# A change to a kernel

A Trainium2 kernel in raw Bass. Each change is traced through the code before it is run; then its result is given, and at the end why.

## The inputs

From the reference program:

~~~python
D_MODEL = 1024
BATCH = 1
SEQ = 256
DEPTH = 1
N_META = 16
GDN_HEADS = 8
GDN_DK = 128
GDN_DV = 128
CONV_WIDTH = 4
CHUNK = 64
ATT_HEADS = 8
ATT_KV_HEADS = 2
ATT_HD = 128
ATT_GROUP = ATT_HEADS // ATT_KV_HEADS
IDX_HEADS = 8
IDX_HD = 64
TOPK_MAX = 256
Q_BLOCK = 128
ROPE_THETA = 10000.0
D_FF = 4 * D_MODEL
EPS = 1e-6
GDN_QK_W = GDN_HEADS * GDN_DK
GDN_V_W = GDN_HEADS * GDN_DV
ATT_Q_W = ATT_HEADS * ATT_HD
ATT_KV_W = ATT_KV_HEADS * ATT_HD
SPLITS = (GDN_QK_W, GDN_QK_W, GDN_V_W, GDN_V_W, GDN_HEADS, GDN_HEADS,
          ATT_Q_W, ATT_KV_W, ATT_KV_W, IDX_HEADS * IDX_HD, IDX_HD, IDX_HEADS,
          D_MODEL, D_MODEL)
N_IN = sum(SPLITS)
DEPTH_2 = 2
N_A_LAYERS = DEPTH_2 // 2
N_B_LAYERS = DEPTH_2 - N_A_LAYERS
RET_HEADS = 4
RET_QK_DIM = D_MODEL // RET_HEADS
RET_V_DIM = 2 * RET_QK_DIM
RET_CHUNK = 128
DIFF_HEAD_DIM = 64
DIFF_HEADS = D_MODEL // (2 * DIFF_HEAD_DIM)
D_FF_2 = ((8 * D_MODEL // 3 + 127) // 128) * 128
CONV_WIDTH_2 = 3
ROPE_BASE = 10000.0
def setup_inputs(seed=0):
    out = dict(first_inputs(seed))
    for name, value in second_inputs(seed + 1).items():
        if name != "x":
            out[name + "_2"] = value
    return out
def setup_inputs(seed=0):
    import zlib
    import numpy as np
    out = dict(_drawn_inputs(seed))
    spreads = {}
    factors = {'post_mlp_norm': 2.693,
     'a_norm_post_2': 4.49,
     'kv_norm_2': 5.011,
     'b_norm_pre_2': 7.735,
     'b_norm_post_2': 63.671,
     'b_subln_2': 58.531,
     'ffn_norm_pre_2': 2.99,
     'ffn_norm_post_2': 4.402,
     'ffn_conv_b_2': 3.004}
    for name, (base, spread) in spreads.items():
        noise = np.random.default_rng([zlib.crc32(name.encode()), seed]).standard_normal(out[name].shape)
        drawn = base * np.exp(spread * noise) if base else spread * noise
        out[name] = __import__('jax').numpy.asarray(drawn.astype(out[name].dtype))
    for name, factor in factors.items():
        out[name] = (out[name] * factor).astype(out[name].dtype)
    return out
~~~

## The kernel

This version passes the check below. Parts that the changes do not touch are left out, as marked.

~~~python
import math
from contextlib import ExitStack
import numpy as np
import concourse.bass as bass
from concourse import mybir
F32 = mybir.dt.float32
F32R = mybir.dt.float32r
ALU = mybir.AluOpType
ACT = mybir.ActivationFunctionType
AX = mybir.AxisListType
P = 128
D = 1024
KT = D // P
NCOL = 256
META = 16
QLO = META - 4
SEQ = 256
T1 = META + SEQ
# ... lines 19 to 29 left out
STREAM = [("small", 1), ("qkv", 12), ("iq", 2), ("av", 1), ("ak", 1), ("aq", 4), ("gb", 4), ("z", 4),
# ... lines 31 to 42 left out
          ("alog", 8), ("dtb", 8), ("lam", 256)]
PCOL = {}
_at = 0
for _name, _count in PARAMS:
    PCOL[_name] = _at
# ... lines 48 to 55 stand in the diff
for _name, _count in CONST1:
    CCOL[_name] = _at
    _at += _count
NC1 = _at
_at = 0
for _name, _count in CONST2:
    CCOL[_name] = _at
    _at += _count
NC2 = _at
# ... lines 65 to 72 stand in the diff
             ("gate", 1), ("hi", 1), ("lo", 1), ("product", 1), ("squares", 1), ("root", 0), ("finish", 0),
             ("gate", 2), ("turn", 0), ("low", 0), ("hi", 2), ("lo", 2),
             ("gate", 3), ("finish", 1), ("hi", 3), ("lo", 3), ("product", 2), ("squares", 2),
             ("gate", 4), ("turn", 1), ("low", 1), ("hi", 4), ("lo", 4),
             ("gate", 5), ("hi", 5), ("lo", 5), ("product", 3), ("squares", 3), ("root", 2), ("finish", 2),
             ("gate", 6), ("turn", 2), ("low", 2), ("hi", 6), ("lo", 6), ("gate", 7), ("finish", 3), ("hi", 7), ("lo", 7)]
DIFF = [("dv", 0), ("dv", 1), ("dk", 0), ("dq", 0), ("dk", 1), ("dq", 1), ("dk", 2), ("dq", 2), ("dk", 3), ("dq", 3),
        ("dv", 2), ("dv", 3)]
STEP_SLOTS = ("iq", "av", "ak", "aq")
GATE_SLOTS = [(name, j) for name in ("gb", "z", "ga") for j in range(4)]
CHUNKS = [(META, P), (META + P, P), (0, META)]
# ... lines 84 to 86 left out
    def link(self, ins):
        ins.then_inc(self.sem, 1)
        self.n = self.n + 1
        self.eng.wait_ge(self.sem, self.n)
def slots(eng, name, step, body=4, chain=None, links=0, lead=0):
# ... lines 92 to 96 left out
        before = chain.n if chain else 0
# ... lines 98 to 106 left out
def program(nc, stream, params, const1, const2, x_in, x_tok, gains, y_out):
    ctx = ExitStack()
    with ctx:
# ... lines 110 to 112 left out
        def at(name, off, shape, dt=F32):
            return nc.alloc_sbuf_tensor_at(name, shape, dt, offset=base + off)
# ... lines 115 to 130 left out
        bcg = nxt("bcg", [P, 2, 17])
# ... lines 132 to 151 left out
        knorm, kroot, kgain, kgrow = (par[:, spare + 17 * n:spare + 17 * n + 17] for n in range(4))
        kmeta = par[0:META, spare + 68:spare + 76]
# ... lines 154 to 159 left out
        B = HB + 8704
# ... lines 161 to 163 left out
        aq = at("aq", B + 43520, [P, 8, SEQ])
        ak = at("ak", B + 51712, [P, 2, T1])
        av = at("av", B + 53888, [P, 3, NCOL])
        iq = at("iq", B + 56960, [P, 4, SEQ])
        ik = at("ik", B + 61056, [P, T1])
        ctmp = at("ctmp", B + 62144, [P, 2, 2, T1])
        lms = (at("lm", B + 62144, [P, 8, T1]), at("lm_b", HB, [P, 8, T1]))
        ibs = (at("ibias", B + 70848, [P, T1]), at("ibias_b", B + 112640, [P, T1]))
# ... lines 172 to 177 stand in the diff
        shi = at("shi", B + 43520, [P, 8, SEQ], F32R)
        slo = at("slo", B + 51712, [P, 8, SEQ], F32R)
        m1 = at("m1", B + 92672, [P, 8, SEQ])
        yo = at("yo", B + 101376, [P, 8, SEQ])
# ... lines 182 to 191 left out
        DEAD = PC + 4 * CCOL["cosa"]
# ... lines 193 to 207 left out
        on = at("on", B + 109568, [P, 2, 8, P])
# ... lines 209 to 266 left out
        AUX = [ctx.enter_context(nc.psum_tensor(f"aux{n}", [P, 512], F32)) for n in range(4)]
        def sem(name):
            return ctx.enter_context(nc.semaphore(name))
# ... lines 270 to 288 left out
        def S(name):
            if name not in named:
                named[name] = sem(name)
            return named[name]
        filled = [0] * 4
        USE = {}
        def use(bank, *names):
            for name in names:
                filled[bank] += 1
                USE[name] = (bank, filled[bank])
        def fill(name):
            bank, n = USE[name]
            if n > 1:
                nc.tensor.wait_ge(aux_free[bank], n - 1)
            return AUX[bank]
        def is_full(ins, name):
            ins.then_inc(aux_full[USE[name][0]], 1)
        def full(eng, name):
            bank, n = USE[name]
            eng.wait_ge(aux_full[bank], n)
            return AUX[bank]
        def is_free(ins, name):
            ins.then_inc(aux_free[USE[name][0]], 1)
# ... lines 312 to 315 left out
        def cst(name, rows=P, t=c1, lo=0, n=None):
            a = CCOL[name] + lo
            width = dict(CONST1 + CONST2)[name] - lo if n is None else n
            return t[0:rows, a:a + width]
        ident = cst("ident")
        use(2, "norm_mix")
        use(3, "small_t")
        turn_at = [0]
        def use_next(*names):
# ... lines 325 to 341 stand in the diff
            for hh in range(H1):
                use(hh % 2, f"tr{t}_{hh}")
                if hh % 4 == 3:
                    use(2 + hh // 4, f"pv{t}_{hh // 4}")
# ... lines 346 to 358 left out
        def use_pair(bank, name):
            for g in range(2):
                use(bank + g, f"{name}_{g}")
        for bank, name in ((0, "vt0_0"), (1, "kt0_0"), (2, "vt1_0"), (3, "kt1_0"), (0, "vt1_1"), (1, "kt1_1"),
                           (2, "gb0_0"), (3, "gb1_0"), (0, "gb1_1"), (1, "kk0_0"), (2, "kk1_0"), (3, "qk1_0"),
                           (0, "kk1_1"), (1, "qk1_1")):
            use(bank, name)
        for k in range(3):
            use(k, f"spread1_{k}")
        use_pair(2, "first_x1")
        use_pair(0, "x1_4")
        use(0, "v0_0")
# ... lines 371 to 403 left out
        for hh in range(4):
            use(hh, f"rs{hh}")
        for hh in range(4):
# ... lines 407 to 444 left out
        def mm3(out, s0, kt, cols, hi, lo, start, stop, swap=False):
# ... lines 446 to 453 left out
        def feature_slot(s0, pair, hi, lo, ready=None, t0=0):
# ... lines 455 to 482 left out
        def token_slot(s0, out, hi, lo, cols, m, t0):
            for kt in range(KT):
                ins = mm3(out, s0, kt, cols, hi[:, kt, t0:t0 + m], lo[:, kt, t0:t0 + m], kt == 0, kt == KT - 1,
                          swap=True)
# ... lines 487 to 499 left out
        pair_first = {}
# ... lines 501 to 516 left out
        def pe_layer(name, hi, lo, body=4, lead=0, ready=None, pre=None):
# ... lines 518 to 533 left out
            def step(s0, it, j):
# ... lines 535 to 543 left out
                else:
                    feature_slot(s0, u0 % 2, hi, lo, ready=ready if j == 0 else None,
                                 t0=QLO if name == "qkv" and j < 4 else 0).then_inc(slot_done, 1)
# ... lines 547 to 555 left out
        def pe_post_layer(pe, name, hi, lo, ready, kts, count, behind=None, pre=None):
# ... lines 557 to 590 left out
        def turn(pre, kt, c):
# ... lines 592 to 626 left out
        def bc(a, n):
            return a.unsqueeze(1).to_broadcast([a.shape[0], n, a.shape[1]])
# ... lines 629 to 635 left out
        def pair_done(eng, u):
            eng.wait_ge(pair_free[u % 2], u // 2 + 1)
# ... lines 638 to 678 left out
        def pool_body(pool, own):
            pool.wait_ge(S("rope"), 6)
            pool_low(pool, FIRST["gb"], FIRST["gb"] + 1)
            pool.wait_ge(S("rope"), 9)
# ... lines 683 to 766 left out
        def act_layer_out(act, own, name, pre=None):
# ... lines 768 to 796 left out
        def act_body(act, own):
# ... lines 798 to 813 left out
            def conv(s0, it, j):
# ... lines 815 to 818 left out
                for t in range(2):
                    col = (2 * j + t) * 4 + 3 + it * 32
                    t0 = QLO if j < 4 else 0
# ... lines 822 to 826 left out
                nc.scalar.activation(qkv[:, bass.ds(2 * j + 8 * it, 2), t0:T1], ctmp[:, u0 % 2, :, t0:T1], ACT.Silu)\
# ... lines 828 to 848 left out
        def act_attend(act, own):
# ... lines 850 to 852 left out
            is_free(nc.scalar.copy(small[0:META, 2, :], b[0:META, 64:88]), "small_t")
            def squares(w, dst, t0):
                nc.scalar.activation(dst[:, :, t0:T1], qkv[:, 8 * w:8 * w + 8, t0:T1], ACT.Square).then_inc(S("l2sq"), 1)
            squares(1, sqk, 0)
            def decay():
                after(act, "small_t")
                nc.scalar.activation(bg[:, :, 0:8], small[:, :, 0:8], ACT.Sigmoid)
                nc.scalar.activation(aexp[:], pcol("alog", 0, 8), ACT.Exp)
                act.wait_ge(S("g_arg"), 1)
# ... lines 862 to 867 stand in the diff
                if name == "av":
# ... lines 869 to 877 stand in the diff
                W = META + P + t * P
                for hh in range(4 * half, 4 * half + 4):
                    b = full(act, f"idx{t}_{hh}")
                    n = t * H1 + hh
                    if n >= 4:
                        act.wait_ge(S("relu_used"), n - 3)
                    is_free(nc.scalar.activation(irelu[:, hh % 4, 0:W], b[:, 0:W], ACT.Relu), f"idx{t}_{hh}")
            for step in PROJECT:
                if step[0] == "idx":
                    relus(step[1], step[2])
                    if step[2] == 0:
                        load_hi(FIRST[("av", "ak")[step[1]]] + 3, 0)
                elif step[0] == "avt":
                    act.wait_ge(S("pad"), 1)
                    b = full(act, "avt0")
# ... lines 893 to 905 stand in the diff
                    if step == ("iq", 1):
                        decay()
            gates = {"gb": gbs, "z": zs, "ga": gas}
            def gate_out(n, func=ACT.Copy):
                name, j = GATE_SLOTS[n]
                dst = gates[name]
                s, u = FIRST[name] + j, pair_first[name] + j
                act.wait_ge(slot_done, s + 1)
                nc.scalar.activation(dst[:, 2 * j:2 * j + 2], PS[u % 2][:, :, META:T1], func)\
                    .then_inc(pair_free[u % 2], 1)
                load_hi(s + 3, 0)
            def exponentials(t):
                W = META + P + t * P
# ... lines 919 to 925 left out
            after(act, "cum")
# ... lines 927 to 989 left out
        def turned_used(eng, t, hh):
            if hh >= 2 or t:
                t0, done = (t, hh - 2) if hh >= 2 else (t - 1, hh + 6)
                if done % 4 == 3:
                    full(eng, f"pv{t0}_{done // 4}")
                else:
                    eng.wait_ge(S("pv_mm"), pv_count(t0, done))
# ... lines 997 to 1005 left out
        def act_gdn(act, own):
# ... lines 1007 to 1040 left out
            nc.scalar.activation(gas[:, 6:8], PS[u % 2][:, :, META:T1], ACT.Sigmoid).then_inc(pair_free[u % 2], 1)
# ... lines 1042 to 1072 left out
            nc.scalar.activation(gss[:], gss[:], ACT.Sqrt, scale=1.0 / P).then_inc(S("ngroot"), 1)
# ... lines 1074 to 1080 left out
        def act_second(act, own):
# ... lines 1082 to 1138 left out
            def exponentials(n):
                for t in (1, 0):
                    W = P + t * P
# ... lines 1142 to 1264 left out
        def dve_layer_out(dve, own, name, pre=None):
# ... lines 1266 to 1269 left out
            def residual(c, lo, hi):
                nc.vector.scalar_tensor_tensor(ht[:, c, lo:hi], yt[:, c, lo:hi], rc[:, c:c + 1], ht[:, c, lo:hi],
                                               ALU.mult, ALU.add).then_inc(S("h_" + tag), 1)
# ... lines 1273 to 1363 left out
        def dve_body(dve, own):
# ... lines 1365 to 1367 left out
            pair_done(dve, 0)
# ... lines 1369 to 1371 left out
            def conv(s0, it, j):
                u0 = pair_first["qkv"] + j
                dve.wait_ge(S("conv_tap"), j + 1 + 4 * it)
                t0 = QLO if j < 4 else 0
                for tap in (2, 1, 0):
                    sh = 3 - tap
                    for t in range(2):
                        col = (2 * j + t) * 4 + tap + it * 32
                        ins = nc.vector.scalar_tensor_tensor(
                            ctmp[:, u0 % 2, t, t0 + sh:T1], PS[u0 % 2][:, t, t0:T1 - sh], pdyn("conv", col),
                            ctmp[:, u0 % 2, t, t0 + sh:T1], ALU.mult, ALU.add)
# ... lines 1383 to 1386 left out
            slots(dve, "qkv", conv, chain=own, links=2, lead=4)
            dve.wait_ge(c1_in, 16)
            dve.wait_ge(S("conv_silu"), 12)
            todo = list(rotations())
# ... lines 1391 to 1396 stand in the diff
                after(dve, name)
                own.link(nc.vector.tensor_tensor(x, x, bc(cst(c, lo=t0, n=W), n), ALU.mult))
                nc.vector.tensor_tensor(x, x, ctmp[:, 0, 0:n, 0:W], ALU.add).then_inc(S("rope"), 1)
                dve.wait_ge(S("rope"), step + 1)
            def scores(t, half):
                W = META + P + t * P
                for hh in range(4 * half, 4 * half + 4):
                    after(dve, f"idx{t}_{hh}")
# ... lines 1405 to 1408 left out
                    if hh == 0:
                        ins = nc.vector.scalar_tensor_tensor(iscore[:, 0:W], irelu[:, hh % 4, 0:W], w,
                                                             cst("past", lo=t * T1, n=W), ALU.mult, ALU.add)
                    else:
                        ins = nc.vector.scalar_tensor_tensor(iscore[:, 0:W], irelu[:, hh % 4, 0:W], w, iscore[:, 0:W],
                                                             ALU.mult, ALU.add)
                    ins.then_inc(S("relu_used"), 1)
            def top_bias(t, between=None):
                W = META + P + t * P
                past = cst("past", lo=t * T1, n=W)
                ibias = ibs[t]
                dve.wait_ge(S("relu_used"), t * H1 + H1)
                for n in range(ROUNDS):
                    if between and n == ROUNDS - 1:
                        between()
                    own.link(nc.vector.max(top8[:], iscore[:, 0:W]))
                    own.link(nc.vector.match_replace(iscore[:, 0:W], top8[:], iscore[:, 0:W], TAKEN))
                own.link(nc.vector.scalar_tensor_tensor(ibias[:, 0:W], iscore[:, 0:W], TAKEN, eps[:, 2:3].to_broadcast([P, W]),
                                                        ALU.is_equal, ALU.mult))
                own.link(nc.vector.scalar_tensor_tensor(ibias[:, 0:W], ibias[:, 0:W], -BIG, past, ALU.add, ALU.add))
            def decay_argument():
                after(dve, "small_t")
                nc.vector.tensor_tensor(gtmp[:, 0], small[:, :, 8:16], bc(pcol("dtb", 0, 8), 3), ALU.add)\
# ... lines 1432 to 1440 left out
            def decay_meta():
                b = full(dve, "sel")
                is_free(nc.vector.tensor_tensor(gtmp[:, 1], wide(b[:, 0:24], 8), bc(cst("head"), 3), ALU.mult), "sel")
                after(dve, "sel")
                nc.vector.tensor_reduce(bcg[:, :, 16:17], gtmp[:, 1, 0:2], AX.X, ALU.add)
                nc.vector.tensor_reduce(knorm[:, 16:17].unsqueeze(2), gtmp[:, 1, 2:3], AX.X, ALU.add).then_inc(S("bcg"), 1)
                dve.wait_ge(S("bcg"), 1)
                own.link(nc.vector.reciprocal(kgain, knorm))
                nc.vector.tensor_tensor(kgain, kgain, bcg[:, 0], ALU.mult).then_inc(S("kgain"), 1)
            def key_norms():
                b = full(dve, "l2t")
                nc.vector.tensor_scalar(kmeta, b[0:META, 40:48], EPS, None, ALU.add)
                nc.vector.tensor_scalar(gqn[:], wide(b[:, 0:32], 16)[:, :, 0:8], EPS, P * P * EPS, ALU.add, ALU.mult)
                is_free(nc.vector.tensor_scalar(knorm[:, 0:16].rearrange("p (c n) -> p c n", n=8),
                                                wide(b[:, 0:32], 16)[:, :, 8:16], EPS, None, ALU.add), "l2t")
            def decay_sums():
                b = full(dve, "cum")
# ... lines 1458 to 1460 left out
                is_free(nc.vector.tensor_tensor(ktsc[:, 8:9], b[:, 28:29], gcum[:, 16:17], ALU.subtract), "cum")
# ... lines 1462 to 1465 left out
            for step in PROJECT:
                if step == ("iq", 0):
                    load_lo(FIRST["ak"], 0)
                elif step[0] == "rot":
# ... lines 1470 to 1472 left out
                elif step[0] == "idx":
                    scores(step[1], step[2])
                elif step[0] == "l2t":
                    key_norms()
# ... lines 1477 to 1483 stand in the diff
            for t in range(2):
                W = META + P + t * P
                lm = lms[t]
                for hh in range(H1):
                    b = full(dve, f"log{t}_{hh}")
                    is_free(nc.vector.scalar_tensor_tensor(lm[:, hh, 0:W], b[:, 0:W], ATT_SCALE, ibs[t][:, 0:W],
                                                           ALU.mult, ALU.add), f"log{t}_{hh}")
# ... lines 1491 to 1494 left out
            for t in range(2):
                W = META + P + t * P
# ... lines 1497 to 1505 left out
            for t in range(2):
                for hh in range(1, H1, 2):
# ... lines 1508 to 1514 left out
                    is_free(nc.vector.tensor_copy(pT[0:META, 1, 2], b[0:META, 2 * P:3 * P]), f"tr{t}_{hh}")
            after(dve, "pv1_1")
            nc.vector.tensor_copy(mkv[:, 0].rearrange("p (h c) -> p h c", c=META), qkv[:, 8:16, 0:META])
            nc.vector.tensor_copy(mkv[:, 1].rearrange("p (h c) -> p h c", c=META), qkv[:, 16:24, 0:META])\
# ... lines 1519 to 1524 left out
            for j in range(4):
# ... lines 1526 to 1531 left out
                nc.vector.tensor_tensor(merged[:, a], merged[:, a], m1[:, a], ALU.add).then_inc(S("merged"), 1)
# ... lines 1533 to 1555 left out
        def dve_gdn(dve, own):
# ... lines 1557 to 1563 left out
            def tokens(s, g):
                b = full(dve, f"kt{s}_{g}")
                dst = ktok if s else kt0
# ... lines 1567 to 1606 left out
                        ins = nc.vector.tensor_tensor(als[a][:, w], ats[a][:, w], bc(cst("levels", n=P), w.stop - w.start),
                                                      ALU.mult)
# ... lines 1609 to 1683 left out
            levels = lambda n: cst("levels", lo=(n - FIRST_LEVEL + 1) * P, n=P)
# ... lines 1685 to 1766 left out
            nc.vector.tensor_tensor(gss[:], gss[:], gqn[:], ALU.add).then_inc(S("ngsum"), 1)
            dve.wait_ge(S("ngroot"), 1)
            own.link(nc.vector.reciprocal(gss[:], gss[:]))
            for g in range(2):
                a = slice(4 * g, 4 * g + 4)
                for s, src in ((1, on[:, 0, a]), (2, wide(AUX[USE[f"o2_{g}"][0]][:], P))):
                    r = gss[:, s - 1, a].unsqueeze(2).to_broadcast([P, 4, P])
                    ins = nc.vector.tensor_tensor(on[:, s - 1, a], src, r, ALU.mult)
# ... lines 1775 to 1790 left out
        def low_after(j):
            load_lo(FIRST["wbd"] + j + 3, 0)
        def rotations():
            yield "rot_ik", ik[:].unsqueeze(1), T1, "cosi", "sini", 0
# ... lines 1795 to 1803 stand in the diff
            after(dve, "rstd_ret")
            nc.vector.tensor_tensor(rcs[:, 0], cst("rcos", t=c2), rstd[:, 0:SEQ], ALU.mult)
            own.link(nc.vector.tensor_tensor(rcs[:, 1], cst("rsin", t=c2), rstd[:, 0:SEQ], ALU.mult))
            cos, sin = rcs[:, 0], rcs[:, 1]
            for name, dst in (("rq", rq), ("rk", rk)):
                for j in range(4):
# ... lines 1810 to 1812 left out
                    nc.vector.tensor_tensor(rt1[:], x, bc(cos, 2), ALU.mult)
                    nc.vector.tensor_tensor(rt2[:], x, bc(sin, 2), ALU.mult).then_inc(pair_free[u % 2], 1)
                    pair_done(dve, u)
                    nc.vector.tensor_tensor(dst[:, 2 * j], rt1[:, 0], rt2[:, 1], ALU.subtract)
                    own.link(nc.vector.tensor_tensor(dst[:, 2 * j + 1], rt1[:, 1], rt2[:, 0], ALU.add))
# ... lines 1818 to 1820 left out
            for hh in range(4):
                b = full(dve, f"rs{hh}")
                dec = cst("decay", t=c2, lo=hh * SEQ, n=SEQ)
                nc.vector.tensor_tensor(rp[:, hh, 0:SEQ], b[:, 0:SEQ], dec, ALU.mult)
                is_free(nc.vector.tensor_tensor(rp[:, hh, SEQ:384], b[:, SEQ:384], dec[:, 0:P], ALU.mult), f"rs{hh}")
            def finish(hh):
# ... lines 1827 to 1830 left out
                for j in (2 * hh, 2 * hh + 1):
                    pair_done(dve, pair_first["rg"] + j)
# ... lines 1833 to 1855 left out
            def project(name, j):
                dst = dk if name == "dk" else dq
# ... lines 1858 to 1862 left out
            def masked(n):
                for t in (1, 0):
                    W = P + t * P
                    past = cst("past2", t=c2, lo=t * SEQ, n=W)
# ... lines 1867 to 1876 left out
            def difference(n, between=()):
# ... lines 1878 to 1881 left out
                for t in range(2):
                    W = P + t * P
# ... lines 1884 to 1889 left out
                for hh in (2 * n, 2 * n + 1):
                    for t in range(2):
                        W = P + t * P
# ... lines 1893 to 1917 left out
            nc.vector.tensor_reduce(lamt[:, 0:2].unsqueeze(2), am[:, 0:2, 0:64], AX.X, ALU.add).then_inc(S("lam"), 1)
# ... lines 1919 to 1997 left out
        def pe_body(pe):
# ... lines 1999 to 2006 left out
            for c, (t0, m) in enumerate(CHUNKS):
                ins = nc.tensor.transpose(b[0:m, 32 * c:32 * c + 24], smf[0:24, t0:t0 + m], ident[0:24, 0:24])
            is_full(ins, "small_t")
            todo = list(rotations())
            def project(name, j):
# ... lines 2012 to 2014 left out
                if name in ("av", "ak"):
# ... lines 2016 to 2019 left out
            def feature_part(s, pair, k0, k1):
                for kt in range(k0, k1):
                    for t in range(2):
                        ins = mm3(PS[pair][:, t, META:T1], s, kt, slice(t * P, t * P + P), xhi[:, kt, META:T1],
                                  xlo[:, kt, META:T1], kt == 0, kt == KT - 1)
                return ins
            def values_turned():
                pair_done(pe, pair_first["av"])
                banks = [fill(f"avt{n}") for n in range(2)]
                for c, (t0, m) in enumerate(CHUNKS):
                    b, o = (banks[0], c * NCOL) if c < 2 else (banks[1], 0)
                    for t in range(2):
                        ins = nc.tensor.transpose(b[0:m, o + t * P:o + t * P + P], avf[:, t, t0:t0 + m], ident)
                    if c:
                        is_full(ins, f"avt{c - 1}")
            def gate_part(n, k0, k1):
                name, j = GATE_SLOTS[n]
                s, u = FIRST[name] + j, pair_first[name] + j
                if k0 == 0:
                    slot_in(s, 0)
                    pair_in(u, 0, 0)
                ins = feature_part(s, u % 2, k0, k1)
                if k1 == KT:
# ... lines 2043 to 2057 stand in the diff
                is_full(ins, name)
            def index_scores(t, half):
                W = META + P + t * P
                pe.wait_ge(S("rope"), 3)
                for hh in range(4 * half, 4 * half + 4):
                    b = fill(f"idx{t}_{hh}")
                    r = slice(64 * (hh % 2), 64 * (hh % 2) + 64)
                    is_full(nc.tensor.matmul(b[:, 0:W], iq[r, hh // 2, t * P:t * P + P], ik[r, 0:W], start=True,
                                             stop=True), f"idx{t}_{hh}")
            def decay_meta():
                pe.wait_ge(S("bg"), 1)
                b = fill("sel")
                nc.tensor.matmul(b[:, 0:16], cst("spread", META), bg[0:META, 2, :], start=True, stop=True)
                after(pe, "l2t")
                is_full(nc.tensor.matmul(b[:, 16:24], cst("spread", META), kmeta, start=True, stop=True), "sel")
            def head_rows():
                after(pe, "l2sum")
                b = fill("l2t")
                for c, (t0, m) in enumerate(CHUNKS):
                    ins = nc.tensor.transpose(b[0:m, 16 * c:16 * c + 16], rhead[0:16, t0:t0 + m], ident[0:16, 0:16])
                is_full(ins, "l2t")
            def decay_sums():
                pe.wait_ge(S("bcg"), 1)
                b = fill("cum")
                g = bcg[:, 1]
                nc.tensor.matmul(b[:, 0:16], cst("upper"), g[:, 0:16], start=True, stop=True)
                nc.tensor.matmul(b[:, 16:17], cst("upper16"), g[:, 16:17], start=True, stop=True)
                nc.tensor.matmul(b[:, 20:28], ones[:], g[:, 0:8], start=True, stop=True)
                is_full(nc.tensor.matmul(b[:, 28:29], cst("ones16"), g[:, 16:17], start=True, stop=True), "cum")
            def logits(t, h0, h1):
                W = META + P + t * P
                for hh in range(h0, h1):
                    b = fill(f"log{t}_{hh}")
                    is_full(nc.tensor.matmul(b[:, 0:W], aq[:, hh, t * P:t * P + P], ak[:, hh // 4, 0:W], start=True,
# ... lines 2092 to 2102 stand in the diff
                    values_turned()
                elif step[0] == "sel":
                    decay_meta()
                elif step[0] == "cum":
# ... lines 2107 to 2115 stand in the diff
            logits(0, 4, 6)
            gate_part(0, 6, 7)
            logits(0, 6, 8)
            gate_part(0, 7, 8)
            for q in range(4):
                logits(1, 2 * q, 2 * q + 2)
                gate_part(1, q, q + 1)
            gate_part(1, 4, 8)
            gate_part(2, 0, 8)
            for t in range(2):
                for hh in range(H1 + 1):
                    if hh % 4 == 0 and hh < H1:
                        pe.wait_ge(S("prob"), 2 * t + hh // 4 + 1)
                    if hh < H1:
                        b = fill(f"tr{t}_{hh}")
                        for c, (t0, m) in enumerate(CHUNKS):
                            if c == 1 and t == 0:
                                continue
                            ins = nc.tensor.transpose(b[0:m, c * P:c * P + P], lms[t][:, hh, t0:t0 + m], ident)
                        is_full(ins, f"tr{t}_{hh}")
                        gate_part(3 + t, hh, hh + 1)
                    if hh:
# ... lines 2138 to 2140 left out
                        b = fill(name) if g % 4 == 0 else AUX[USE[name][0]]
                        cs = [c for c in range(3) if t or c != 1]
                        for c in cs:
                            ins = nc.tensor.matmul(b[:, (g % 4) * P:(g % 4) * P + P],
                                                   av[:, c, (g // 4) * P:(g // 4) * P + P], pT[:, g % 2, c],
                                                   start=c == 0, stop=c == 2)
                        if g % 4 == 3:
                            is_full(ins, name)
# ... lines 2149 to 2186 left out
        def feat(s, base, q):
            if s == 0:
                return mkv[:, base // 8 - 1]
            t0 = META + (s - 1) * P
# ... lines 2191 to 2226 left out
        def pe_gdn(pe):
# ... lines 2228 to 2362 left out
            for n in range(4):
                pe.wait_ge(S("ngon"), n // 2 + 1)
                after(pe, f"o2_{n // 2}")
                b = fill(f"ng{n}")
                for q in range(2):
                    for s in range(2):
# ... lines 2369 to 2382 stand in the diff
            pair_in(u0, it, 2)
            for c in range(2):
                ins = token_slot(s0, PS[u0 % 2][:, c, 0:NCOL], hi, lo, slice(0, NCOL), P, c * P)
            ins.then_inc(slot_done, 1)
        def pe_tokens(pe, name, hi, lo):
            slots(pe, name, lambda s0, it, j: pe_token_slot(name, s0, it, j, hi, lo))
        def pe_second(pe):
# ... lines 2390 to 2395 left out
            for hh in range(4):
                b = fill(f"rs{hh}")
# ... lines 2398 to 2402 left out
                is_full(ins, f"rs{hh}")
            def product(hh):
                after(pe, f"rs{hh}")
                for j in (2 * hh, 2 * hh + 1):
                    pair_done(pe, pair_first["rv" if hh else "ra"] + j - (2 if hh else 0))
                banks = [fill(f"ro{hh}_{t}") for t in range(2)]
                ins = nc.tensor.matmul(banks[0][:], rp[:, hh, 0:P], rv[:, hh, 0], start=True, stop=True)
                is_full(ins, f"ro{hh}_0")
                nc.tensor.matmul(banks[1][:], rp[:, hh, P:SEQ], rv[:, hh, 0], start=True, stop=False)
                ins = nc.tensor.matmul(banks[1][:], rp[:, hh, SEQ:384], rv[:, hh, 1], start=False, stop=True)
                is_full(ins, f"ro{hh}_1")
# ... lines 2414 to 2427 left out
            def project(name, j, halves=(0, 1)):
                i = DIFF.index((name, j))
                s, u = FIRST["dx"] + i, pair_first["dx"] + i
                if 0 in halves:
                    slot_in(s, 0)
                    pair_in(u, 0, 0)
                    if name == "dq":
                        pe.wait_ge(aux_free[USE["turn_diff3"][0]], USE["turn_diff3"][1])
# ... lines 2436 to 2446 left out
            def scores(n):
                for name in ("dk", "dq"):
                    pair_done(pe, pair_first["dx"] + DIFF.index((name, n)))
                for t in (1, 0):
                    W = P + t * P
# ... lines 2452 to 2572 left out
def tiles_of(v):
    return np.ascontiguousarray(v.reshape(-1, P).T)
def slots_of(w):
    k, n = w.shape
    if k % D:
        w = np.concatenate([w, np.zeros((-k % D, n), w.dtype)])
        k = w.shape[0]
    return w.reshape(k // D, KT, P, n // NCOL, NCOL).transpose(3, 0, 2, 1, 4).reshape(-1, P, KT, NCOL)
def halves_of(w):
    w = np.concatenate([w, np.zeros((-w.shape[0] % 512, D), w.dtype)])
    return w.reshape(-1, 4, P, 2, 512).transpose(3, 0, 2, 1, 4).reshape(-1, P, KT, NCOL)
def mixed_of(k, q, v):
    s = {"dk": slots_of(k), "dq": slots_of(q), "dv": slots_of(v)}
    return np.stack([s[name][j] for name, j in DIFF])
def turned_halves_of(w):
    return halves_of(w).reshape(2, 2, P, KT, NCOL).transpose(1, 0, 2, 3, 4).reshape(-1, P, KT, NCOL)
def pairs_of(w):
    g, u = w[:, :FF2].reshape(D, FT2, P), w[:, FF2:].reshape(D, FT2, P)
    return slots_of(np.stack([g, u], 2).reshape(D, 2 * FF2))
def constants():
    f = np.float32
    i = np.arange(P)
    same16 = (i[:, None] // 16) == (i[None, :] // 16)
    up = i[:, None] <= i[None, :]
    c = {"ident": np.eye(P), "window": np.tile(np.arange(32) == 15, (P, 1)), "upper": up, "upper16": up & same16, "ones16": same16,
         "spread": (i[:, None] == i[None, :] % 16), "head": i[:, None] // 16 == np.arange(8)[None, :]}
# ... lines 2599 to 2602 left out
        col = i[None, :] // b
        lev.append(-((col % 2 == 1) & (i[:, None] // b == col - 1)).astype(f))
    c["levels"] = np.concatenate(lev, 1)
    pos = np.arange(T1, dtype=f)
    for tag, dim in (("a", 128), ("i", 64)):
# ... lines 2608 to 2618 stand in the diff
    inv = (f(1.0) / (f(10000.0) ** np.linspace(0.0, 1.0, P, dtype=f))).astype(f)
    ang = inv[:, None] * p2[None, :]
    c["rcos"], c["rsin"] = np.cos(ang), np.sin(ang)
    log_gamma = np.log1p(-np.power(2.0, -5.0 - np.arange(4)))
    rel = p2[None, :] - i[:, None]
    c["decay"] = np.concatenate([np.where(rel >= 0, np.exp(lg * np.maximum(rel, 0)) / 16.0, 0.0) for lg in log_gamma], 1)
    c["past2"] = np.concatenate([np.where(p2[None, :] <= (t * P + i)[:, None], 0.0, -BIG) for t in range(2)], 1)
    return (np.concatenate([np.asarray(c[n], f) for n, _ in CONST1], 1),
            np.concatenate([np.asarray(c[n], f) for n, _ in CONST2], 1))
def laid_out(v):
    w = v["w_in"][0]
    at = np.cumsum([0, 1024, 1024, 1024, 1024, 8, 8, 1024, 256, 256, 512, 64, 8, 1024, 1024])
    gq, gk, gv, gz, gb, ga, aq, ak, av, iq, ik, iw, gate_a, gate_b = (w[:, a:b] for a, b in zip(at[:-1], at[1:]))
    small = np.concatenate([ik, ik, gb, ga, iw, np.zeros((D, NCOL - 152), w.dtype)], 1)
    ain = v["a_w_in_2"][0]
    kv = v["w_kv_2"]
    parts = {"small": small, "qkv": w[:, 0:3072], "iq": iq, "av": av, "ak": ak, "aq": aq, "z": gz, "ga": gate_a,
# ... lines 2636 to 2640 left out
    for name, count in STREAM:
        if name[:2] == "fu":
            s = pairs_of(v["ffn_w_up_2"][int(name[2])])
        elif name == "dx":
            s = mixed_of(kv[:, 0:1024], v["b_w_q_2"][0], kv[:, 1024:2048])
        elif name == "do":
            s = turned_halves_of(parts[name])
        elif name in ("wout", "down", "ro"):
            s = halves_of(parts[name])
        elif name in ("fd0", "fd1"):
# ... lines 2651 to 2655 left out
    cols = {"pre_mix": tiles_of(v["pre_mix_norm"][0]),
# ... lines 2657 to 2661 left out
            "alog": np.tile(v["a_log"][0][None], (P, 1)), "dtb": np.tile(v["dt_bias"][0][None], (P, 1)),
            "lam": np.tile(v["b_lambda_2"][0].reshape(1, 256), (P, 1))}
# ... lines 2664 to 2671 left out
    return {"gains": np.tile(np.stack(post)[:, None], (1, P, 1)),
# ... lines 2673 to 2686 left out
~~~

## The check

Each version is built for the chip and then run in the instruction-level simulator with its race detector on. The run must end, and the outputs must be finite and agree with the reference within bounds. A version can fail by a data race, a semaphore race, a deadlock, NaN or inf, wrong values, a read of memory that it has not written, or a refusal by the build. The simulator fills memory that was never written with NaN and refuses most reads of bytes that still belong to an earlier tile. The race detector takes semaphore waits and drains, with what follows from them, as order. Queue order serves between TensorE's matmuls and transposes, except in the row-tile case below; on another engine it does not order a compute instruction's write after an earlier compute instruction's read, whatever the distance. It also counts as data races, when nothing orders them, two engines on one PSUM bank and 32-partition quadrant, reads included; two matmuls from different row tiles of one tiling mode into one bank and quadrant; and two Pool instructions in which different Q7 cores both read or both write the same 16 partitions, the cores being counted from each operand's start partition. A wait on an engine's compute instruction covers its earlier compute instructions. Most reads of SBUF or PSUM bytes last written under another tensor's name are refused, padding included.

## Change 1, to the kernel above

~~~diff
--- before.py
+++ after.py
@@ -48,8 +48,7 @@
     _at += _count
 NPAR = _at
 CONST1 = [("ident", 128), ("window", 32), ("upper", 128), ("upper16", 128), ("ones16", 128), ("spread", 128), ("head", 8),
-          ("levels", 4 * 128), ("cosa", T1), ("sina", T1), ("cosi", T1), ("sini", T1), ("turna", 128),
-          ("turni", 128), ("past", 2 * T1)]
+          ("levels", 4 * 128), ("cosa", T1), ("sina", T1), ("cosi", T1), ("sini", T1), ("turni", 128), ("past", 2 * T1)]
 CONST2 = [("rcos", SEQ), ("rsin", SEQ), ("decay", 4 * SEQ), ("past2", 2 * SEQ)]
 CCOL = {}
 _at = 0
@@ -65,8 +64,9 @@
 NLEVEL = 7
 FIRST_LEVEL = 4
 BLOCK = 1 << FIRST_LEVEL
-PROJECT = [("rot", 0), ("iq", 0), ("iq", 1), ("rot", 1), ("rot", 2), ("av", 0), ("idx", 0, 0), ("lo", "aq", 0), ("lo", "aq", 1),
-           ("l2", 0), ("idx", 0, 1), ("l2t", 0), ("sel", 0), ("ak", 0), ("avt", 0), ("top", 0), ("cum", 0), ("idx", 1, 0), ("lo", "aq", 2), ("rot", 3), ("rot", 4),
+PROJECT = [("rot", 0), ("iq", 0), ("iq", 1), ("rot", 1), ("rot", 2), ("av", 0), ("idx", 0, 0), ("lo", "aq", 0),
+           ("l2", 0), ("idx", 0, 1), ("lo", "aq", 1), ("l2", 1), ("l2t", 0), ("ak", 0), ("avt", 0), ("top", 0),
+           ("sel", 0), ("idx", 1, 0), ("cum", 0), ("lo", "aq", 2), ("rot", 3), ("rot", 4),
            ("aq", 0), ("idx", 1, 1), ("lo", "aq", 3), ("aq", 1), ("rot", 5), ("top", 1), ("aq", 2), ("rot", 6), ("aq", 3),
            ("rot", 7)]
 RETENTION = [("gate", 0), ("hi", 0), ("lo", 0), ("product", 0), ("squares", 0),
@@ -172,6 +172,8 @@
         iscore = at("iscore", B + 71936, [P, T1])
         iwork = at("iwork", B + 73024, [P, T1])
         irelu = at("irelu", B + 74112, [P, 4, T1])
+        akr = at("akr", B + 67584, [P, 2, T1])
+        aqr = at("aqr", B + 82560, [P, 8, SEQ])
         zs = at("zs", B + 76288, [P, 8, SEQ])
         gas = at("gas", B + 84480, [P, 8, SEQ])
         gbs = at("gbs", B + 92672, [P, 8, SEQ])
@@ -325,17 +327,21 @@
             for name in names:
                 use(turn_at[0] % 4, name)
                 turn_at[0] += 1
-        ROT = ["rot_ik", "rot_iq0", "rot_iq1", "rot_ak0", "rot_ak1"] + [f"rot_aq{n}" for n in range(4)]
+        ROT = ["rot_ik", "rot_iq0", "rot_iq1"]
         for step in PROJECT:
             if step[0] == "rot":
-                use_next(ROT[step[1]])
+                if step[1] < 3:
+                    use_next(ROT[step[1]])
+            elif step[0] == "idx" and step[2]:
+                others = [b for b in range(4) if b != USE[("l2sum", "cum")[step[1]]][0]]
+                for hh in range(4, 8):
+                    use(others[hh % 3], f"idx{step[1]}_{hh}")
             elif step[0] == "idx":
                 use_next(*[f"idx{step[1]}_{hh}" for hh in range(4 * step[2], 4 * step[2] + 4)])
             elif step[0] == "avt":
                 use_next("avt0", "avt1")
-            elif step[0] in ("l2", "l2t", "sel", "cum"):
+            elif step[0] in ("l2t", "sel", "cum") or step == ("l2", 0):
                 use_next({"l2": "l2sum"}.get(step[0], step[0]))
-        use_next(ROT[8])
         for t in range(2):
             use_next(*[f"log{t}_{hh}" for hh in range(H1)])
         for t in range(2):
@@ -862,6 +868,9 @@
                 own.link(nc.scalar.activation(gtmp[:, 1], gtmp[:, 0], ACT.Abs))
                 own.link(nc.scalar.activation(gtmp[:, 1], gtmp[:, 1], ACT.Exp, scale=-1.0))
                 nc.scalar.activation(gtmp[:, 1], gtmp[:, 1], ACT.Ln, bias=ones[:, 0:1]).then_inc(S("g_ln"), 1)
+            def exchange(dst, src, name):
+                for lo in (0, 64):
+                    act.dma_start(dst[lo:lo + 64], src[64 - lo:P - lo]).then_inc(S(name), 16)
             def project_out(name, j):
                 s, u = FIRST[name] + j, pair_first[name] + j
                 act.wait_ge(slot_done, s + 1)
@@ -869,9 +878,14 @@
                     nc.scalar.copy(avf[:], PS[u % 2][:, :, 0:T1]).then_inc(pair_free[u % 2], 1)
                 elif name == "ak":
                     nc.scalar.copy(ak[:], PS[u % 2][:, :, 0:T1]).then_inc(pair_free[u % 2], 1)
+                    pair_done(act, u)
+                    exchange(akr[:], ak[:], "swap_ak")
                 else:
                     dst = iq if name == "iq" else aq
                     nc.scalar.copy(dst[:, 2 * j:2 * j + 2], PS[u % 2][:, :, META:T1]).then_inc(pair_free[u % 2], 1)
+                    if name == "aq":
+                        pair_done(act, u)
+                        exchange(aqr[:, 2 * j:2 * j + 2], aq[:, 2 * j:2 * j + 2], f"swap_aq{j}")
                 if name not in ("av", "ak"):
                     load_hi(s + 3, 0)
             def relus(t, half):
@@ -893,13 +907,13 @@
                     is_free(nc.scalar.copy(av[:, 0:2], wide(b[:], NCOL)), "avt0")
                     b = full(act, "avt1")
                     is_free(nc.scalar.copy(av[0:META, 2], b[0:META, 0:NCOL]), "avt1")
-                elif step[0] == "l2":
+                elif step[0] == "cum":
+                    act.wait_ge(S("bcg"), 1)
+                    own.link(nc.scalar.activation(kroot, knorm, ACT.Sqrt))
+                elif step == ("l2", 1):
                     b = full(act, "l2sum")
                     is_free(nc.scalar.copy(rhead[0:16, 0:T1], b[0:16, 0:T1]), "l2sum")
                 elif step[0] in STEP_SLOTS:
-                    if step[0] == "ak":
-                        act.wait_ge(S("bcg"), 1)
-                        own.link(nc.scalar.activation(kroot, knorm, ACT.Sqrt))
                     project_out(step[0], step[1])
                     if step == ("iq", 0):
                         squares(0, sqq, META)
@@ -1391,6 +1405,13 @@
             def rotate(step):
                 name, x, W, c, sn, t0 = todo[step]
                 n = x.shape[1]
+                if step > 2:
+                    dve.wait_ge(S("swap_ak" if step < 5 else f"swap_aq{step - 5}"), 32)
+                    nc.vector.tensor_tensor(name, name, bc(cst(sn, lo=t0, n=W), n), ALU.mult)
+                    own.link(nc.vector.tensor_tensor(x, x, bc(cst(c, lo=t0, n=W), n), ALU.mult))
+                    nc.vector.tensor_tensor(x, x, name, ALU.add).then_inc(S("rope"), 1)
+                    dve.wait_ge(S("rope"), step + 1)
+                    return
                 b = full(dve, name)
                 is_free(nc.vector.tensor_tensor(ctmp[:, 0, 0:n, 0:W], wide(b[:, 0:n * W], W),
                                                 bc(cst(sn, lo=t0, n=W), n), ALU.mult), name)
@@ -1477,7 +1498,7 @@
                 elif step[0] == "sel":
                     decay_meta()
                 elif step[0] == "top":
-                    top_bias(step[1], between=None if step[1] else decay_sums)
+                    top_bias(step[1], between=decay_sums if step[1] else None)
                 elif step[0] == "lo":
                     low_of(step[1], step[2])
             rotate(8)
@@ -1795,9 +1816,9 @@
             for n in range(2):
                 yield f"rot_iq{n}", iq[:, 2 * n:2 * n + 2], SEQ, "cosi", "sini", META
             for n in range(2):
-                yield f"rot_ak{n}", ak[:, n:n + 1], T1, "cosa", "sina", 0
+                yield akr[:, n:n + 1], ak[:, n:n + 1], T1, "cosa", "sina", 0
             for n in range(4):
-                yield f"rot_aq{n}", aq[:, 2 * n:2 * n + 2], SEQ, "cosa", "sina", META
+                yield aqr[:, 2 * n:2 * n + 2], aq[:, 2 * n:2 * n + 2], SEQ, "cosa", "sina", META
         def dve_second(dve, own):
             dve_idle_layer("ra")
             dve.wait_ge(c2_in, 16)
@@ -2043,15 +2064,11 @@
                     ins.then_inc(slot_done, 1)
             def rotation(step):
                 name, x, W, c, sn, t0 = todo[step]
-                turn = cst("turni" if c == "cosi" else "turna")
+                turn = cst("turni")
                 if name == "rot_ik":
                     pair_done(pe, 0)
-                elif name[:6] == "rot_iq":
+                else:
                     pair_done(pe, pair_first["iq"] + int(name[6:]))
-                elif name[:6] == "rot_ak":
-                    pair_done(pe, pair_first["ak"])
-                else:
-                    pair_done(pe, pair_first["aq"] + int(name[6:]))
                 b = fill(name)
                 for n in range(x.shape[1]):
                     ins = nc.tensor.matmul(b[:, n * W:n * W + W], turn, x[:, n], start=True, stop=True)
@@ -2092,11 +2109,12 @@
                                              stop=True), f"log{t}_{hh}")
             for step in PROJECT:
                 if step[0] == "rot":
-                    rotation(step[1])
+                    if step[1] < 3:
+                        rotation(step[1])
                 elif step[0] == "idx":
                     index_scores(step[1], step[2])
                 elif step[0] == "l2":
-                    pe_head_sums(pe)
+                    pe_head_sums(pe, step[1])
                 elif step[0] == "l2t":
                     head_rows()
                 elif step[0] == "avt":
@@ -2107,9 +2125,7 @@
                     decay_sums()
                 elif step[0] in STEP_SLOTS:
                     project(step[0], step[1])
-            gate_part(0, 0, 2)
-            rotation(8)
-            gate_part(0, 2, 5)
+            gate_part(0, 0, 5)
             pe.wait_ge(S("rope"), 9)
             logits(0, 0, 4)
             gate_part(0, 5, 6)
@@ -2369,14 +2385,16 @@
                         ins = nc.tensor.transpose(b[:, q * SEQ + s * P:q * SEQ + s * P + P], on[:, s, 2 * n + q], ident)
                 is_full(ins, f"ng{n}")
                 branch(3, 4 + n, 5 + n)
-        def pe_head_sums(pe):
-            b = fill("l2sum")
-            pe.wait_ge(S("l2sq"), 2)
-            for n in (*range(8, 16), *range(8)):
+        def pe_head_sums(pe, part):
+            if part == 0:
+                pe.wait_ge(S("l2sq"), 2)
+            b = AUX[USE["l2sum"][0]] if part else fill("l2sum")
+            for n in (*range(13, 16), *range(8)) if part else range(8, 13):
                 src, t0 = (sqk, 0) if n >= 8 else (sqq, META)
                 a = CCOL["window"] + 15 - n
                 ins = nc.tensor.matmul(b[0:16, t0:T1], c1[:, a:a + 16], src[:, n % 8, t0:T1], start=n == 8, stop=n == 7)
-            is_full(ins, "l2sum")
+            if part:
+                is_full(ins, "l2sum")
         def pe_token_slot(name, s0, it, j, hi, lo):
             u0 = pair_first[name] + j
             slot_in(s0, it)
@@ -2608,11 +2626,11 @@
         inv = (f(10000.0) ** (-np.arange(0, dim, 2, dtype=f) / f(dim))).astype(f)
         ang = pos[None, :] * inv[i % (dim // 2)][:, None]
         c["cos" + tag], c["sin" + tag] = np.cos(ang), np.sin(ang)
-        turn = np.zeros((P, P), f)
-        for m in range(P):
-            lo = m % dim < dim // 2
-            turn[m + dim // 2 if lo else m - dim // 2, m] = -1.0 if lo else 1.0
-        c["turn" + tag] = turn
+    c["sina"] = np.where((i < 64)[:, None], -c["sina"], c["sina"])
+    c["turni"] = np.zeros((P, P), f)
+    for m in range(P):
+        lo = m % 64 < 32
+        c["turni"][m + 32 if lo else m - 32, m] = -1.0 if lo else 1.0
     past = [np.where(pos[None, :] <= (META + t * P + i)[:, None], 0.0, -BIG) for t in range(2)]
     c["past"] = np.concatenate(past, 1)
     p2 = np.arange(SEQ, dtype=f)
~~~

### Trace

1. The hunks, in order.
   - CONST1 drops `turna`, so NC1 shrinks by 128 columns.
   - PROJECT is reordered: `l2` splits into parts 0 and 1, and `sel`, `cum` and `("lo","aq",1)` move later.
   - `akr` and `aqr` are new buffers.
   - The AUX bank schedule changes: no banks for ak/aq rotations, and a three-bank rule for idx heads 4 to 7.
   - ACT gains `exchange` DMAs (semaphores `swap_ak`, `swap_aq0..3`) and moves the `kroot` Sqrt to `cum`; `l2sum` is copied at `("l2",1)`.
   - DVE rotates steps 3 to 8 from the swapped copies, and `decay_sums` moves into the second `top_bias`.
   - PE loses six rotations, and `pe_head_sums` takes a part.
   - On the host, `sina` is signed and only `turni` is built.

2. Is the arithmetic the same? The old matrix gave out[m] = -x[m+64] for m < 64 and x[m-64] otherwise, times sin. `exchange` with lo=0 copies src[64:128] to dst[0:64]; lo=64 copies src[0:64] to dst[64:128]. `np.where((i < 64)[:, None], -c["sina"], c["sina"])` puts the minus on the low half. The product is equal. `turni` with half 32 repeats the old values for dim 64.

3. Addresses. `akr` holds 2*272*4 = 2176 bytes, B+67584 to 69760. `ctmp` ends at 62144+4352 = 66496, so it is clear; `lm` (62144 to 70848) overlaps. `aqr` holds 8192 bytes, 82560 to 90752, over `zs` (to 84480) and `gas` (to 92672). `irelu` ends at 78464 and is clear.

4. Can a later tenant overwrite the copies too soon? DVE writes `lm` only after `rotate(8)`, which ends in `dve.wait_ge(S("rope"), 9)`. `zs` starts with gate slot 4, whose ACT write waits on `slot_done`; its PE matmuls stand behind `pe.wait_ge(S("rope"), 9)`. `gas` follows in slots 8 to 11. Both overwrites are ordered after the last `aqr` read.

5. Can the exchange overwrite an earlier tenant still being read? The placements of `sqk`, `sqq`, `avf` and `rhead` are left out. If the squares lie there, ACT passes `full(act, "l2sum")` at `("l2",1)`, before `ak` and every `aq`, and that follows the last PE read of both. The printed lines show no conflicting tenant.

6. Is each DMA ordered with its source and its consumer? ACT copies `ak`, increments `pair_free`, then `pair_done(act, u)` waits for that count before `exchange`. The Trainium skill's DMA page says only the full increment means data landed, and warns about partial counts when two DMAs share a semaphore. Here two increments of 16 are the whole supply and DVE waits for 32, so neither can be outstanding. Each `aq` pair has its own name. Step 4 reuses the already satisfied `swap_ak`.

7. DVE rotation, step 3: `name` is `akr[:,0:1]`, shape [P,1,272]. It is multiplied by sin, `x` by cos with `own.link`, whose wait also covers the earlier multiply; then the add increments `rope` to 4 and DVE waits for it. In step 5 the shape is [P,2,256] with t0=16. In step 8 `rope` reaches 9. `x` is changed in place only after both copies landed, so the DMA read is closed. All operands are F32 SBUF from partition 0.

8. AUX banks by hand, after `norm_mix` on 2 and `small_t` on 3. rot_ik 0, rot_iq0 1, rot_iq1 2; idx0_0..3 on 3,0,1,2; l2sum on 3 (use 3). For idx0_4..7, others = [0,1,2], so banks 1,2,0,1. Then l2t 0, avt0 1, avt1 2, sel 3, idx1_0..3 on 0,1,2,3, cum 0. For idx1_4..7, others = [1,2,3], so banks 2,3,1,2. Logits start at turn 17, bank 1. Every allocation follows PE order, and `cum` is in USE before `("idx",1,1)` looks it up.

9. Does the split accumulation survive? Part 0 issues n=8..12 with start at n=8; part 1 issues 13..15 and 0..7 with stop at 7. Idx heads between them use banks 0, 1 and 2 only. The PSUM page limits a `first_mm` clear to its own bank and quadrants, so the open sum in bank 3 keeps its bits. `fill("l2sum")` already waited for idx0_0 to be freed, and nobody reads bank 3 until `is_full` in part 1.

10. Does a moved step deadlock? PE `sel` (bank 3, use 4) waits for three frees; ACT gives the third at `("l2",1)`. It also needs `bg`, which DVE increments after ACT's `decay()` following iq1, and `l2t` freed by `key_norms`, both earlier. DVE finishes top 0, then frees `sel`; idx1_3 on bank 3 needs that free. ACT's relus(1,0) need `relu_used` of 5 to 8, supplied by scores for t=0. ACT's `cum` waits `bcg` 1, from DVE's `sel`, which waits for nothing later on ACT.

11. `cum` on bank 0 needs idx1_0 freed (count 5), given by relus(1,0). It then stays full until DVE's last round in top 1. Do PE fills before that need bank 0? idx1_4..7 do not; the first is log0_3, after `rope` 9, which follows top 1. For rotations: rot3 needs `swap_ak`, rot5 needs aq0, which ACT issues before relus(1,1), and rot6..8 need aq1..3 while DVE is past top 1. No cycle appears.

12. Moved reads: the Sqrt reads `knorm` columns 0..15 from `key_norms` and column 16 from `decay_meta`; the `bcg` increment stands on the column 16 reduction and covers both. Removed PE `pair_done` waits guarded only the removed matmuls; logits wait `rope` 9, which follows the `swap` semaphores. The remainder of `decay_sums` and the `kroot` readers are left out; its ACT reader visible here, `after(act, "cum")`, still waits for the later release.

13. `DEAD` starts at `cosa`, whose offset is unchanged, but the constant region after it shrinks by 512 bytes. Its tenants are left out, so no overflow can be shown. The five new semaphores sit against a limit whose other users are partly left out.

14. Weighing: no printed line yields a failure. The riskiest new access is the `aqr` exchange over the later `zs` and `gas`, closed by `pe.wait_ge(S("rope"), 9)` after and the 32 wait before. Remaining doubt lies in hidden tenants of `aqr`, `akr` and `DEAD`. The forecast is a pass.

Verdict before the run: it passes the check (chance of passing: 77 in 100).

### Result

The version passed the check.

## Why change 1 passed

A near version failed with a semaphore race:

~~~text
SemaphoreRace: Activation (I-775) increments semaphore 160:swap from 32 to 48 and is not ordered after DVE (I-2951)'s wait for it >= 32, which can be met by Activation (I-747) (incremented it to 16), Activation (I-748) (incremented it to 32) and also by Activation (I-748) (incremented it to 32) and this update: on hardware the wait may pass after either.
~~~

From that version to this one:

~~~diff
--- before.py
+++ after.py
@@ -333,8 +333,8 @@
                 if step[1] < 3:
                     use_next(ROT[step[1]])
-            elif step == ("idx", 0, 1):
-                others = [b for b in range(4) if b != USE["l2sum"][0]]
+            elif step[0] == "idx" and step[2]:
+                others = [b for b in range(4) if b != USE[("l2sum", "cum")[step[1]]][0]]
                 for hh in range(4, 8):
-                    use(others[hh % 3], f"idx0_{hh}")
+                    use(others[hh % 3], f"idx{step[1]}_{hh}")
             elif step[0] == "idx":
                 use_next(*[f"idx{step[1]}_{hh}" for hh in range(4 * step[2], 4 * step[2] + 4)])
@@ -869,7 +869,7 @@
                 own.link(nc.scalar.activation(gtmp[:, 1], gtmp[:, 1], ACT.Exp, scale=-1.0))
                 nc.scalar.activation(gtmp[:, 1], gtmp[:, 1], ACT.Ln, bias=ones[:, 0:1]).then_inc(S("g_ln"), 1)
-            def exchange(dst, src):
+            def exchange(dst, src, name):
                 for lo in (0, 64):
-                    act.dma_start(dst[lo:lo + 64], src[64 - lo:P - lo]).then_inc(S("swap"), 16)
+                    act.dma_start(dst[lo:lo + 64], src[64 - lo:P - lo]).then_inc(S(name), 16)
             def project_out(name, j):
                 s, u = FIRST[name] + j, pair_first[name] + j
@@ -880,5 +880,5 @@
                     nc.scalar.copy(ak[:], PS[u % 2][:, :, 0:T1]).then_inc(pair_free[u % 2], 1)
                     pair_done(act, u)
-                    exchange(akr[:], ak[:])
+                    exchange(akr[:], ak[:], "swap_ak")
                 else:
                     dst = iq if name == "iq" else aq
@@ -886,5 +886,5 @@
                     if name == "aq":
                         pair_done(act, u)
-                        exchange(aqr[:, 2 * j:2 * j + 2], aq[:, 2 * j:2 * j + 2])
+                        exchange(aqr[:, 2 * j:2 * j + 2], aq[:, 2 * j:2 * j + 2], f"swap_aq{j}")
                 if name not in ("av", "ak"):
                     load_hi(s + 3, 0)
@@ -1407,5 +1407,5 @@
                 n = x.shape[1]
                 if step > 2:
-                    dve.wait_ge(S("swap"), 32 * max(1, step - 3))
+                    dve.wait_ge(S("swap_ak" if step < 5 else f"swap_aq{step - 5}"), 32)
                     nc.vector.tensor_tensor(name, name, bc(cst(sn, lo=t0, n=W), n), ALU.mult)
                     own.link(nc.vector.tensor_tensor(x, x, bc(cst(c, lo=t0, n=W), n), ALU.mult))
~~~

The easiest place to break was the completion of the half-swap DMAs. Each `exchange` issues two, one per half, and DVE may multiply only after both have landed.

The near version counted all five exchanges on one semaphore, `swap`. DVE waited for `32 * max(1, step - 3)`: 32 at steps 3 and 4, and 160 at step 8. Its message shows the wait for 32 meant to be met by I-747 and I-748, while I-775 raises `swap` from 32 to 48 unordered with that wait. I-775 is likely the first DMA of the `aq` exchange for j=0, since the message names no tile. Three increments of 16 could then compete for a count of 32.

This version gives each exchange its own name. `.then_inc(S(name), 16)` runs twice per name, and `dve.wait_ge(S("swap_ak" if step < 5 else f"swap_aq{step - 5}"), 32)` needs the whole supply. The deciding rule is in the message and in the Trainium skill's DMA page: DMAs in flight on one semaphore can fill each other's counts.

Before each exchange, `pair_done(act, u)` orders the DMA behind the ScalarE copy. Afterwards logits and the `z` and `ga` gates stand behind `pe.wait_ge(S("rope"), 9)`.

The trace in hindsight. Step 6 decided it: two increments of 16 per name are the whole supply for a wait of 32, exactly what the near version lacked. The bank walk in step 8 recounts correctly: `l2sum` on 3, `cum` on 0, logits from turn 17 on bank 1. The deadlock walks in steps 10 and 11 hold too. The diff's first hunk is a separate matter that the message does not report: under `use_next`, idx1_4..7 would take banks 1, 2, 3 and 0, so idx1_7 would wait for the release of `cum`, which DVE gives in top 1 only after idx1_7 is used. By reading, that is a deadlock, and the three-bank rule checked in steps 8 and 11 avoids it. Steps 5 and 13 rested on left-out lines. Step 5's order by `l2sum` covers only the squares; `avf` is still read by PE after the `ak` exchange, so its address mattered. The pass settles the doubts over tenants of `akr`, `aqr` and `DEAD` and over the semaphore total for the check; it shows nothing about a chip, which was not run.

To carry over. When a change has several DMAs in flight feed one consumer, check that every wait needs the entire supply its semaphore can have received by then, leaving out increments ordered after the ones it counts, since a later DMA's increments can otherwise stand in for an earlier one's.
